# Two-layer sequence block with LRU, Fourier and mLSTM mixers

A Trainium2 kernel in raw Bass, and a series of changes to it. Each change is traced through the code, then its result is given.

The kernel normalises and modulates 1152 tokens, then runs phases that share one SBUF region starting at `zone`; among them `lru` and `fourier` walk the KC = 8 channel blocks of the first layer. Projection weights come in numbered pairs of two slots: the sync queue loads `WRAW`, the scalar engine writes the rounded part `WHI`, the vector engine writes the remainder `WLO`, and the tensor engine multiplies in `project`. The counters `w_loaded`, `w_hi`, `w_lo` and `w_used` order these steps. A wait for a split or a product names the count `pair * 2 + slot + 1`, a wait for a slot to be free names two less, and `w_loaded` counts 16 per pair. In `lru` each block also convolves, multiplies by gate weights in `GW`, runs a scan and stores `YT` to `y_dram`; `outputs` later reads `y_dram` back.

## The inputs

The reference program's inputs, by name, type and shape:

~~~text
x_prompt: float32 [1, 128, 1024]
x_sample: float32 [1, 1024, 1024]
c: float32 [1, 1024]
state_lru: float32 [1, 1, 2, 1024]
state_mlstm_C: float32 [1, 1, 2, 8, 128, 256]
state_mlstm_n: float32 [1, 1, 2, 8, 128]
state_mlstm_m: float32 [1, 1, 2, 8]
c_ctx: float32 [1024]
w_mod: float32 [2, 1024, 3072]
b_mod: float32 [2, 3072]
g_pre: float32 [2, 1024]
g_post: float32 [2, 1024]
w_in_e: float32 [1, 1024, 4096]
conv_w: float32 [1, 4, 1024]
conv_b: float32 [1, 1024]
w_rg: float32 [1, 2, 8, 128, 128]
b_rg: float32 [1, 2, 1024]
w_ig: float32 [1, 2, 8, 128, 128]
b_ig: float32 [1, 2, 1024]
lru_lambda: float32 [1, 2, 1024]
w_four: float32 [1, 8, 128, 128]
b_four: float32 [1, 1024]
w_out_e: float32 [1, 2048, 1024]
w_in_o: float32 [1, 1024, 8224]
b_if: float32 [1, 2, 2, 8]
w_out_o: float32 [1, 2048, 1024]
~~~

## The kernel

This version passes the check below. Parts that the changes do not touch are left out, as marked.

~~~python
import numpy as np
import concourse.bass as bass
from concourse import mybir
F32, F32R = mybir.dt.float32, mybir.dt.float32r
ALU = mybir.AluOpType
ACT = mybir.ActivationFunctionType
ds = bass.ds
P = 128
D = 1024
KC = D // P
NCTX, NLAT = 128, 1024
T = NCTX + NLAT
NT = T // P
NJ, JW = 3, T // 3
H = 8
EPS = 1e-6
GAP = 3
TP = T + GAP
JP = TP // 3
LAT = NCTX + GAP
FFT_A = NLAT // P
TAP, CB, HBR, HBI, NEG, POS, H0 = 0, 4, 5, 6, 7, 8, 9
NPRM = 15
class Chain:
    def __init__(self, eng, sem, base=0):
        self.eng, self.sem, self.base, self.n = eng, sem, base, 0
    def link(self, ins):
        ins.then_inc(self.sem, 1)
        self.n += 1
        self.eng.wait_ge(self.sem, self.base + self.n)
def build(nc, a, out):
    sem = nc.alloc_semaphore
# ... lines 33 to 39 left out
    HHI = sb("h_hi", [P, KC, T], F32R)
    HLO = sb("h_lo", [P, KC, T], F32R)
    WRAW = sb("w_raw", [P, 2, KC * P])
    WHI = sb("w_hi", [P, 2, KC * P], F32R)
    WLO = sb("w_lo", [P, 2, KC * P], F32R)
    IDENT = sb("ident", [P, P])
    ONES = sb("ones", [P, P])
    AM = sb("mod_scale", [P, 2, KC, 2])
    SH = sb("mod_shift", [P, 2, KC, 2])
    GP = sb("mod_gate", [P, 2, KC, 2])
    zone = bottom[0]
    PS = nc.alloc_psum_tensor("psum_groups", [P, 2, 3, 512], F32)
    PX = nc.alloc_psum_tensor("psum_extra", [P, 2, 512], F32)
    y_dram = nc.dram_tensor("y_scratch", (16, P, T), F32).ap()
    x_dram = nc.dram_tensor("x_scratch", (KC, P, T), F32).ap()
    SEGS = ((0, NCTX, 1), (NCTX, T, 0))
    w_loaded = [sem("w_loaded_0"), sem("w_loaded_1")]
    w_hi, w_lo, w_used = sem("w_hi_ready"), sem("w_lo_ready"), sem("w_used")
    def w_load(sp, pair, slot, src):
        if not isinstance(pair, int) or pair >= 1:
            sp.wait_ge(w_lo, pair * 2 + slot - 1)
        sp.dma_start(WRAW[:, slot, :].rearrange("p (k n) -> p k n", k=src.shape[1]), src).then_inc(w_loaded[slot], 16)
    def w_split_hi(act, pair, slot):
        act.wait_ge(w_loaded[slot], (pair + 1) * 16)
        if not isinstance(pair, int) or pair >= 1:
            act.wait_ge(w_used, pair * 2 + slot - 1)
        act.activation(WHI[:, slot, :], WRAW[:, slot, :], ACT.Copy).then_inc(w_hi, 1)
    def w_split_lo(dve, pair, slot):
        dve.wait_ge(w_hi, pair * 2 + slot + 1)
        dve.tensor_tensor(WLO[:, slot, :], WRAW[:, slot, :], WHI[:, slot, :].bitcast(F32), ALU.subtract).then_inc(w_lo, 1)
    def in_tile(w, col):
        return w.rearrange("(k p) n -> p k n", p=P)[:, :, ds(col, P)]
    def project(pe, pair, slot, group, hi, lo, k0=0, start=True, stop=True, ready=None):
        pe.wait_ge(w_lo, pair * 2 + slot + 1)
        for k in range(KC):
# ... lines 75 to 82 left out
    def projected(eng, pair, slot):
        eng.wait_ge(w_used, pair * 2 + slot + 1)
    def out_tile(w, half, col):
        return w.rearrange("(h k p) n -> h p k n", h=2, p=P)[half][:, :, ds(col, P)]
    hhi, hlo = (lambda k: HHI[:, k, :]), (lambda k: HLO[:, k, :])
    def by_bank(ap, w=JW):
        return ap.rearrange("p (j n) -> p j n", n=w)
    norm_zone = [zone]
    XT = sb("xT", [P, KC, T], at=norm_zone)
    TMP = sb("norm_tmp", [P, 2, T], at=norm_zone)
    SQ = sb("squares", [P, 2, T], at=norm_zone)
    RSTD = sb("rstd_rows", [96, JW], at=norm_zone)
# ... lines 95 to 144 left out
    def setup():
        z = list(norm_zone)
        XR = sb("x_rows", [P, 2, D], at=z)
        WM = sb("w_mod_rows", [P, 2, 3 * D], at=z)
        CD = sb("cond", [P, 2, KC], at=z)
        SC = sb("cond_silu", [P, 2, KC], at=z)
        BM = sb("b_mod", [P, 2, 24], at=z)
        GN = sb("norm_gains", [P, 2, 2, KC], at=z)
        MD = sb("mod", [P, 24, 2], at=z)
        ZERO = sb("zeros", [P, 48], at=z)
# ... lines 155 to 199 left out
        def _(pe):
            pe.wait_ge(const_in, 32)
            for t in range(NT):
                pe.wait_ge(x_in[t % 2], 16 * (t // 2 + 1))
                if t >= 2:
                    pe.wait_ge(xT_act if t % 2 else xT_dve, t // 2)
                for k in range(KC):
                    ins = pe.transpose(PS[:, t % 2, k // 4, (k % 4) * P:(k % 4 + 1) * P],
                                       XR[:, t % 2, k * P:(k + 1) * P], IDENT[:])
                ins.then_inc(x_turned, 1)
            def modulation(l):
                if l == 0:
                    pe.wait_ge(zero_ready, 1)
                    pe.wait_ge(cond_ready, 1)
                else:
                    pe.wait_ge(mod_ready, 1)
                pe.matmul(PX[:, 0, 0:48], ONES[:], ZERO[:], start=True, stop=False, skip_group_check=True)
                for k in range(KC):
                    pe.wait_ge(wm_in[k % 2], 16 * ((KC * l + k) // 2 + 1))
                    for j in range(24):
                        ins = pe.matmul(PX[:, 0, 2 * j:2 * j + 2], WM[:, k % 2, j * P:(j + 1) * P], SC[:, :, k],
                                        start=False, stop=k == KC - 1, skip_group_check=True)
                    ins.then_inc(wm_used, 1)
                    if k == KC - 1:
                        pe.wait_ge(wm_used, KC * (l + 1))
                        pe.sem_inc(mod_done, 1)
            stats_pe(pe, 0, SQ)
            modulation(0)
            modulation(1)
        @block.scalar
        def _(act):
            act.wait_ge(cond_in, 32)
            act.activation(SC[:], CD[:], ACT.Tanh, scale=0.5).then_inc(cond_tanh, 1)
            for t in range(1, NT, 2):
                act.wait_ge(x_turned, t + 1)
                act.activation(XT[:, :, t * P:(t + 1) * P],
                               PS[:, 1, 0:2, :].rearrange("p b (k n) -> p (b k) n", n=P), ACT.Copy).then_inc(xT_act, 1)
            act.wait_ge(xT_act, 4)
            act.wait_ge(xT_dve, 5)
            stats_act(act, 0, lambda k: XT[:, k, :], SQ)
            w_split_hi(act, 0, 0)
            act.wait_ge(mod_ready, 1)
            h_act(act, 0, TMP)
        @block.vector
        def _(dve):
            ch = Chain(dve, dve_chain)
            dve.memset(ZERO[:], 0.0).then_inc(zero_ready, 1)
            dve.wait_ge(cond_tanh, 1)
            ch.link(dve.scalar_tensor_tensor(SC[:], SC[:], 1.0, CD[:], ALU.add, ALU.mult))
            dve.tensor_scalar(SC[:], SC[:], 0.5, None, ALU.mult).then_inc(cond_ready, 1)
            for t in range(0, NT, 2):
                dve.wait_ge(x_turned, t + 1)
                dve.tensor_copy(XT[:, :, t * P:(t + 1) * P],
                                PS[:, 0, 0:2, :].rearrange("p b (k n) -> p (b k) n", n=P)).then_inc(xT_dve, 1)
            stats_dve(dve, 0)
            def modulation(l):
                dve.wait_ge(mod_done, l + 1)
                dve.wait_ge(gains_in, 16 * 6)
                ch.link(dve.tensor_tensor(MD[:], PX[:, 0, 0:48].rearrange("p (j c) -> p j c", c=2),
                                          BM[:, l, :].unsqueeze(2).to_broadcast([P, 24, 2]), ALU.add))
                dve.tensor_copy(SH[:, l], MD[:, 0:8, :])
                ch.link(dve.tensor_scalar(AM[:, l], MD[:, 8:16, :], 1.0, None, ALU.add))
                ch.link(dve.tensor_tensor(AM[:, l], AM[:, l], GN[:, 0, l, :].unsqueeze(2).to_broadcast([P, 8, 2]),
                                          ALU.mult))
                dve.tensor_tensor(GP[:, l], MD[:, 16:24, :], GN[:, 1, l, :].unsqueeze(2).to_broadcast([P, 8, 2]),
                                  ALU.mult).then_inc(mod_ready, 1)
            modulation(0)
            w_split_lo(dve, 0, 0)
            dve.wait_ge(xT_act, 4)
            h_dve(dve, 0, lambda k: XT[:, k, :], TMP)
            modulation(1)
# ... lines 271 to 281 left out
    def lru():
        z = [zone]
        PRM = sb("lru_params", [P, KC, NPRM], at=z)
        LAM = sb("lru_lambda", [P, 2, KC], at=z)
        LT = sb("lru_softplus", [P, 3, 2 * KC], at=z)
        GW = sb("gate_weights", [P, 4, P], at=z)
        XA = sb("xa_padded", [P, TP + 3], at=z)
        XC = sb("xa_convolved", [P, TP], at=z)
        GZ = sb("za_silu", [P, T], at=z)
        ZH = sb("za_half", [P, T], at=z)
        T1 = sb("gate_r", [P, 2, TP], at=z)
        T2 = sb("gate_i", [P, 2, TP], at=z)
        A = sb("decay", [P, 2, TP], at=z)
        HT = sb("tanh_then_state", [P, 2, TP], at=z)
        YT = sb("lru_y", [P, T], at=z)
        FIN = sb("lru_final", [P, 2, KC], at=z)
        prm_in, gw_in = sem("lru_params_loaded"), sem("gate_weights_loaded")
        mm = sem("lru_products")
        r_out, i_out, z_out, x_out = sem("r_evacuated"), sem("i_evacuated"), sem("za_evacuated"), sem("xa_evacuated")
        pads, conv, gated, squared, var1, root, y_ready, y_out = (sem(s) for s in (
            "pads_zero", "xa_conv_ready", "za_tanh_ready", "decay_ready", "one_minus_a2_ready", "root_ready",
            "lru_y_ready", "lru_y_stored"))
        lam_exp, prm_ready, fin_out = sem("lambda_exp"), sem("lru_params_ready"), sem("lru_final_stored")
        r_tanh = sem("gate_r_read")
        dve_chain = sem("lru_dve_chain")
        s_in = [sem("lru_lam_abs")]
        block = nc.Block()
        block.__enter__()
        @block.gpsimd
        def _(pool):
            def gate_weights(i):
                for n, w in enumerate((a["w_rg"], a["w_ig"])):
                    pool.dma_start(GW[:, 2 * n:2 * n + 2, :], w[0][:, ds(i, 1)].rearrange("d a p n -> p (d a) n")
                                   ).then_inc(gw_in, 16)
            def store_y(i):
                pool.wait_ge(y_ready, i + 1)
                pool.dma_start(y_dram[ds(i, 1)].rearrange("a p t -> p (a t)"), YT[:]).then_inc(y_out, 16)
            gate_weights(0)
            with pool.Fori(0, KC - 1) as i:
                pool.wait_ge(mm, i * 4 + 4)
                gate_weights(i + 1)
                store_y(i)
            store_y(KC - 1)
            pool.wait_ge(y_out, 16 * KC)
        @block.sync
        def _(sp):
            with nc.allow_non_contiguous_dma("vectors, one element per partition"):
                by_channel = "(k p) -> p k"
                for j in range(4):
                    sp.dma_start(PRM[:, :, TAP + j], a["conv_w"][0, j].rearrange(by_channel, p=P)).then_inc(prm_in, 16)
                sp.dma_start(PRM[:, :, CB], a["conv_b"][0].rearrange(by_channel, p=P)).then_inc(prm_in, 16)
                for d in range(2):
                    for col, src in ((HBR, a["b_rg"][0, d]), (HBI, a["b_ig"][0, d]), (H0, a["state_lru"][0, 0, d])):
                        sp.dma_start(PRM[:, :, 5 * d + col], src.rearrange(by_channel, p=P)).then_inc(prm_in, 16)
                    sp.dma_start(LAM[:, d, :], a["lru_lambda"][0, d].rearrange(by_channel, p=P)).then_inc(prm_in, 16)
            with sp.Fori(0, KC - 1) as i:
                w_load(sp, i + 1, 0, in_tile(a["w_in_e"][0], i * P + P))
                w_load(sp, i + 1, 1, in_tile(a["w_in_e"][0], i * P + P + D))
            for slot in range(2):
                w_load(sp, KC, slot, in_tile(a["w_in_e"][0], (2 + slot) * D))
            sp.wait_ge(y_ready, KC)
            with nc.allow_non_contiguous_dma("final states, one element per partition"):
                for d in range(2):
                    sp.dma_start(out["new_lru"][0, 0, d].rearrange("(k p) -> p k", p=P), FIN[:, d, :]).then_inc(fin_out, 16)
            sp.wait_ge(fin_out, 32)
        @block.tensor
        def _(pe):
            def block_of(i, first):
                if not first:
                    pe.wait_ge(r_out, i * 2)
                project(pe, i, 0, 0, hhi, hlo)
                if not first:
                    pe.wait_ge(i_out, i * 2)
                project(pe, i, 1, 1, hhi, hlo)
                pe.wait_ge(gw_in, i * 32 + 32)
                pe.wait_ge(conv, i + 1)
                for d in range(2):
                    for what in range(2):
                        if what == 0:
                            pe.wait_ge(*((r_out, i * 2 + 1) if d else (x_out, i + 1)))
                        else:
                            pe.wait_ge(*((i_out, i * 2 + 1) if d else (z_out, i + 1)))
                        for j in range(NJ):
                            ins = pe.matmul(PS[:, what, j, 0:JP], GW[:, 2 * what + d, :], XC[:, j * JP:(j + 1) * JP],
                                            start=True, stop=True)
                        ins.then_inc(mm, 1)
            block_of(0, True)
            with pe.Fori(1, KC) as i:
                block_of(i, False)
        def prm(i, col):
            return PRM[:, ds(i, 1), col]
        @block.scalar
        def _(act):
            w_split_hi(act, 0, 1)
            act.wait_ge(prm_in, 16 * 13)
            act.activation(LT[:, 0, :], LAM[:].rearrange("p d k -> p (d k)"), ACT.Abs).then_inc(s_in[0], 1)
            act.wait_ge(s_in[0], 1)
            act.activation(LT[:, 0, :], LT[:, 0, :], ACT.Exp, scale=-1.0).then_inc(lam_exp, 1)
            act.wait_ge(pads, 1)
            act.wait_ge(prm_ready, 1)
            def block_of(i, first):
                projected(act, i, 0)
                if not first:
                    act.wait_ge(conv, i)
                act.activation(XA[:, 2:2 + NCTX], PS[:, 0, 0, 0:NCTX], ACT.Copy)
                act.activation(XA[:, 2 + LAT:2 + JW + GAP], PS[:, 0, 0, NCTX:JW], ACT.Copy)
                act.activation(by_bank(XA[:, 2 + JW + GAP:2 + TP]), PS[:, 0, 1:3, 0:JW], ACT.Copy).then_inc(x_out, 1)
                w_split_hi(act, i + 1, 0)
                projected(act, i, 1)
                if not first:
                    act.wait_ge(y_ready, i)
                act.activation(by_bank(GZ[:]), PS[:, 1, :, 0:JW], ACT.Tanh, scale=0.5)
                act.activation(by_bank(ZH[:]), PS[:, 1, :, 0:JW], ACT.Copy, scale=0.5).then_inc(z_out, 1)
                for d in range(2):
                    act.wait_ge(mm, i * 4 + 1 + 2 * d)
                    act.activation(by_bank(T1[:, d, :], JP), PS[:, 0, :, 0:JP], ACT.Tanh, scale=0.5,
                                   bias=prm(i, HBR + 5 * d)).then_inc(r_out, 1)
                    act.wait_ge(mm, i * 4 + 2 + 2 * d)
                    act.activation(by_bank(T2[:, d, :], JP), PS[:, 1, :, 0:JP], ACT.Tanh, scale=0.5,
                                   bias=prm(i, HBI + 5 * d)).then_inc(i_out, 1)
                    act.wait_ge(r_out, i * 2 + 1 + d)
                    act.activation(A[:, d, :], T1[:, d, :], ACT.Exp, scale=prm(i, NEG + 5 * d),
                                   bias=prm(i, NEG + 5 * d)).then_inc(r_tanh, 1)
                    act.activation(HT[:, d, :], T1[:, d, :], ACT.Tanh, scale=prm(i, POS + 5 * d),
                                   bias=prm(i, POS + 5 * d)).then_inc(r_tanh, 1)
                    act.wait_ge(r_tanh, i * 4 + 2 + 2 * d)
                    act.activation(T1[:, d, :], A[:, d, :], ACT.Square).then_inc(squared, 1)
                w_split_hi(act, i + 1, 1)
                for d in range(2):
                    act.wait_ge(var1, i * 2 + 1 + d)
                    act.activation(T1[:, d, :], T1[:, d, :], ACT.Sqrt, scale=0.25).then_inc(root, 1)
            block_of(0, True)
            with act.Fori(1, KC) as i:
                block_of(i, False)
        @block.vector
        def _(dve):
            ch = Chain(dve, dve_chain)
            dve.memset(XA[:], 0.0).then_inc(pads, 1)
            w_split_lo(dve, 0, 1)
            dve.wait_ge(prm_in, 16 * 13)
            dve.wait_ge(lam_exp, 1)
            log1p(dve, ch, LT[:, 0, :], LT[:, 1, :], LT[:, 2, :])
            lam = LAM[:].rearrange("p d k -> p (d k)")
            ch.link(dve.tensor_scalar(LT[:, 0, :], lam, -1.0, 0.0, ALU.mult, ALU.max))
            ch.link(dve.tensor_tensor(LT[:, 1, :], LT[:, 0, :], LT[:, 1, :], ALU.add))
# ... lines 427 to 429 left out
                dve.tensor_scalar(PRM[:, :, POS + 5 * d], sp_d, 4.0, None, ALU.mult)
                for col in (HBR, HBI):
                    ins = dve.tensor_scalar(PRM[:, :, col + 5 * d], PRM[:, :, col + 5 * d], 0.5, None, ALU.mult)
            ins.then_inc(prm_ready, 1)
            dve.wait_ge(prm_ready, 1)
            before, LINKS = ch.n, 12
            def block_of(i, first):
                dve.wait_ge(x_out, i + 1)
                if not first:
                    dve.wait_ge(mm, i * 4)
                ch.link(dve.tensor_scalar(XC[:], XA[:, 0:TP], prm(i, TAP), prm(i, CB), ALU.mult, ALU.add))
                for j in range(1, 4):
                    ins = dve.scalar_tensor_tensor(XC[:], XA[:, j:j + TP], prm(i, TAP + j), XC[:], ALU.mult, ALU.add)
                    if j < 3:
                        ch.link(ins)
                ins.then_inc(conv, 1)
                w_split_lo(dve, i + 1, 0)
                dve.wait_ge(z_out, i + 1)
                ch.link(dve.scalar_tensor_tensor(GZ[:], GZ[:], 1.0, ZH[:], ALU.add, ALU.mult))
                dve.wait_ge(conv, i + 1)
                for d in range(2):
                    dve.wait_ge(i_out, i * 2 + 1 + d)
                    dve.scalar_tensor_tensor(T2[:, d, :], T2[:, d, :], 1.0, XC[:], ALU.add, ALU.mult)
                    dve.wait_ge(squared, i * 2 + 1 + d)
                    dve.scalar_tensor_tensor(T1[:, d, :], T1[:, d, :], 1.0, HT[:, d, :], ALU.add,
                                             ALU.mult).then_inc(var1, 1)
                w_split_lo(dve, i + 1, 1)
                for d in range(2):
                    dve.wait_ge(root, i * 2 + 1 + d)
                    ch.link(dve.tensor_tensor(T2[:, d, :], T2[:, d, :], T1[:, d, :], ALU.mult))
                    for t0, t1, h0 in ((0, NCTX, 0.0), (LAT, TP, prm(i, H0 + 5 * d))):
                        w = slice(t0, t1) if d == 0 else slice(t1 - 1, None if t0 == 0 else t0 - 1, -1)
                        ins = dve.tensor_tensor_scan(HT[:, d, w], A[:, d, w], T2[:, d, w], h0, op0=ALU.mult, op1=ALU.add)
                    ch.link(ins)
                    dve.tensor_copy(FIN[:, d, ds(i, 1)], HT[:, d, NCTX - 1:NCTX] if d == 0 else HT[:, d, 0:1])
                for n, (t0, t1, p0) in enumerate(((0, NCTX, 0), (NCTX, T, LAT))):
                    ch.link(dve.tensor_tensor(HT[:, 0, p0:p0 + t1 - t0], HT[:, 0, p0:p0 + t1 - t0],
                                              HT[:, 1, p0:p0 + t1 - t0], ALU.add))
                if not first:
                    dve.wait_ge(y_out, i * 16)
                ch.link(dve.tensor_tensor(YT[:, 0:NCTX], HT[:, 0, 0:NCTX], GZ[:, 0:NCTX], ALU.mult))
                ch.link(dve.tensor_tensor(YT[:, NCTX:T], HT[:, 0, LAT:TP], GZ[:, NCTX:T], ALU.mult))
                dve.sem_inc(y_ready, 1)
            block_of(0, True)
            assert ch.n == before + LINKS, ch.n - before
            with dve.Fori(1, KC) as i:
                ch.base, ch.n = before + i * LINKS, 0
                block_of(i, False)
        block.__exit__(None, None, None)
    def fourier():
        z = [zone]
        CH = sb("channel_dft", [P, 2, P], at=z)
        TB = sb("token_dft", [P, 8, 2, P], at=z)
        WF = sb("w_four", [P, 2, P], at=z)
        CW = sb("channel_weights", [P, 2, P], at=z)
        B4 = sb("b_four", [P, KC], at=z)
        XB = sb("xb", [P, T], at=z)
        GZ = sb("zb_silu", [P, T], at=z)
        ZH = sb("zb_half", [P, T], at=z)
        Z = sb("token_major", [P, NT, 2, P], at=z)
        S = sb("butterfly", [P, 2, 4, 2, P], at=z)
        M = sb("butterfly_mid", [P, 4, 2, P], at=z)
        TF = sb("transformed", [P, 8, 2, P], at=z)
        YT = sb("fourier_y", [P, T], at=z)
# ... lines 494 to 496 left out
        f_done, ua_done, ub_done = sem("dft_product"), sem("ua_product"), sem("ub_product")
        xb_out, ua_out, ub_out, zb_out, y_ready, y_out = (sem(s) for s in (
            "xb_ready", "ua_ready", "ub_ready", "zb_ready", "fourier_y_ready", "fourier_y_stored"))
        tf_ready = sem("token_transform_ready")
# ... lines 501 to 505 left out
        def _(sp):
            sp.dma_start(CH[:], a["channel_dft"]).then_inc(table_in, 16)
            sp.dma_start(TB[:], a["token_dft"]).then_inc(table_in, 16)
            with nc.allow_non_contiguous_dma("a vector, one element per partition"):
                sp.dma_start(B4[:], a["b_four"][0].rearrange("(k p) -> p k", p=P)).then_inc(table_in, 16)
            with sp.Fori(0, KC - 1) as i:
                w_load(sp, i + KC + 1, 0, in_tile(a["w_in_e"][0], i * P + P + 2 * D))
                w_load(sp, i + KC + 1, 1, in_tile(a["w_in_e"][0], i * P + P + 3 * D))
                sp.wait_ge(y_ready, i + 1)
                sp.dma_start(y_dram[ds(i + KC, 1)].rearrange("a p t -> p (a t)"), YT[:]).then_inc(y_out, 16)
            for slot in range(2):
                w_load(sp, 2 * KC, slot, out_tile(a["w_out_e"][0], slot, 0))
            sp.wait_ge(y_ready, KC)
            sp.dma_start(y_dram[2 * KC - 1], YT[:]).then_inc(y_out, 16)
            sp.wait_ge(y_out, 16 * KC)
        @block.gpsimd
        def _(pool):
            for slot in range(2):
                pool.dma_start(WF[:, slot, :], a["w_four"][0, slot]).then_inc(wf_in[slot], 16)
            with pool.Fori(0, KC // 2 - 1) as m:
                for slot in range(2):
                    pool.wait_ge(cw_done, m * 2 + 1 + slot)
                    pool.dma_start(WF[:, slot, :], a["w_four"][0][ds(m * 2 + 2 + slot, 1)].rearrange("a p n -> p (a n)")
                                   ).then_inc(wf_in[slot], 16)
        @block.tensor
        def _(pe):
            pe.wait_ge(table_in, 48)
            def channel_weights(m, slot):
# ... lines 534 to 539 left out
                ins.then_inc(cw_done, 1)
            def to_tokens(first, last, bank, done):
                for t in range(first, last):
                    ins = pe.matmul(bank(t - first), XB[:, t * P:(t + 1) * P], CW[:].rearrange("p a n -> p (a n)"),
                                    start=True, stop=True, skip_group_check=True)
                ins.then_inc(done, 1)
            def token_transform(i):
                pe.wait_ge(tf_ready, i + 1)
                pe.wait_ge(zb_out, i + 1)
                for k1 in range(8):
                    for part in range(2):
                        pe.matmul(PS[:, 1, k1 // 4, (k1 % 4) * P:(k1 % 4 + 1) * P], TF[:, k1, part, :],
                                  TB[:, k1, part, :], start=part == 0, stop=part == 1, skip_group_check=True)
                for part in range(2):
                    ins = pe.matmul(PS[:, 1, 2, 0:P], Z[:, 0, part, :], TB[:, 0, part, :],
                                    start=part == 0, stop=part == 1)
                ins.then_inc(f_done, 1)
            def group(i, m, slot, first):
                channel_weights(m, slot)
                if not first:
                    pe.wait_ge(ua_out, i)
                project(pe, i + KC, 0, 0, hhi, hlo)
                if not first:
                    token_transform(i - 1)
                pe.wait_ge(xb_out, i + 1)
                pe.wait_ge(cw_out, m * 2 + slot + 1)
                if not first:
                    pe.wait_ge(ub_out, i)
                to_tokens(0, 6, lambda t: PS[:, 0, t // 2, t % 2 * 256:t % 2 * 256 + 256], ua_done)
                to_tokens(6, 9, lambda t: PX[:, t // 2, t % 2 * 256:t % 2 * 256 + 256], ub_done)
                if not first:
                    pe.wait_ge(y_ready, i)
                project(pe, i + KC, 1, 1, hhi, hlo)
            group(0, 0, 0, True)
            group(1, 0, 1, False)
            with pe.Fori(1, KC // 2) as m:
                for slot in range(2):
                    group(m * 2 + slot, m, slot, False)
            token_transform(KC - 1)
        @block.scalar
        def _(act):
            def group(i, first):
                if not first:
                    w_split_hi(act, i + KC, 1)
                act.wait_ge(cw_done, i + 1)
                if not first:
                    act.wait_ge(ub_done, i)
                act.activation(CW[:].rearrange("p a n -> p (a n)"), PX[:, 1, 256:512], ACT.Copy).then_inc(cw_out, 1)
                projected(act, i + KC, 0)
                act.activation(by_bank(XB[:]), PS[:, 0, :, 0:JW], ACT.Copy).then_inc(xb_out, 1)
                w_split_hi(act, i + KC + 1, 0)
                act.wait_ge(ua_done, i + 1)
                flat = PS[:, 0].rearrange("p b (t r n) -> p (b t) r n", t=2, r=2)
                act.activation(Z[:, 0], flat[:, 0], ACT.Copy, scale=float(np.sqrt(NLAT / NCTX)))
                act.activation(Z[:, 1:6], flat[:, 1:6], ACT.Copy).then_inc(ua_out, 1)
                act.wait_ge(ub_done, i + 1)
                act.activation(Z[:, 6:8], PX[:, 0, :].rearrange("p (t r n) -> p t r n", t=2, r=2), ACT.Copy)
                act.activation(Z[:, 8], PX[:, 1, 0:256].rearrange("p (r n) -> p r n", r=2), ACT.Copy).then_inc(ub_out, 1)
                projected(act, i + KC, 1)
                act.activation(by_bank(GZ[:]), PS[:, 1, :, 0:JW], ACT.Tanh, scale=0.5)
                act.activation(by_bank(ZH[:]), PS[:, 1, :, 0:JW], ACT.Copy, scale=0.5).then_inc(zb_out, 1)
            group(0, True)
            with act.Fori(1, KC) as i:
                group(i, False)
        @block.vector
        def _(dve):
            ch = Chain(dve, dve_chain)
            def tt(o, x, y, op):
                return dve.tensor_tensor(o, x, y, op)
            def eight_points(i):
                add, sub = ALU.add, ALU.subtract
                dve.wait_ge(ub_out, i + 1)
# ... lines 612 to 638 left out
                tt(TF[:, 7, 1], M[:, 2, 1], M[:, 3, 0], add).then_inc(tf_ready, 1)
            def gate(i):
                dve.wait_ge(zb_out, i + 1)
                ch.link(dve.scalar_tensor_tensor(GZ[:], GZ[:], 1.0, ZH[:], ALU.add, ALU.mult))
            def outputs(i, first):
                dve.wait_ge(f_done, i + 1)
                if not first:
                    dve.wait_ge(y_out, i * 16)
                b4 = B4[:, ds(i, 1)]
                by_k1 = "p (k2 k1) -> p k1 k2"
                dve.scalar_tensor_tensor(YT[:, 0:NCTX], PS[:, 1, 2, 0:P], b4, GZ[:, 0:NCTX], ALU.add, ALU.mult)
                ch.link(dve.scalar_tensor_tensor(
                    YT[:, NCTX:T].rearrange(by_k1, k1=8), PS[:, 1, 0:2, :].rearrange("p b (k n) -> p (b k) n", n=P), b4,
                    GZ[:, NCTX:T].rearrange(by_k1, k1=8), ALU.add, ALU.mult))
                dve.sem_inc(y_ready, 1)
            def group(i):
                if not isinstance(i, int) or i:
                    w_split_lo(dve, i + KC, 1)
                if not isinstance(i, int) or i:
                    outputs(i - 1, isinstance(i, int))
                w_split_lo(dve, i + KC + 1, 0)
                eight_points(i)
                gate(i)
            dve.wait_ge(table_in, 48)
            group(0)
            before, LINKS = ch.n, 8
            group(1)
            assert ch.n == before + LINKS, ch.n - before
            with dve.Fori(2, KC) as i:
                ch.base, ch.n = before + (i - 1) * LINKS, 0
                group(i)
            ch.base, ch.n = before + (KC - 1) * LINKS, 0
            outputs(KC - 1, False)
        block.__exit__(None, None, None)
    def outputs(l, w_out, pair0, next_tiles):
        z = [zone]
        YHI = sb(f"y_hi_{l}", [P, 2 * KC, T], F32R, at=z)
        OUT = sb(f"out_{l}", [P, KC, T], at=z)
        z = list(norm_zone)
        ROWS = sb(f"out_rows_{l}", [P, 2, D], at=z)
# ... lines 679 to 690 left out
        def _(sp):
            for q in range(4):
                dst = (HHI if q < 2 else HLO)[:, 4 * (q % 2):4 * (q % 2) + 4, :].bitcast(F32)
                sp.dma_start(dst, y_dram[4 * q:4 * q + 4].rearrange("k p t -> p k t")).then_inc(y_in[q], 16)
            with sp.Fori(0, KC - 1) as o:
                for half in range(2):
                    w_load(sp, o + pair0 + 1, half, out_tile(w_out, half, o * P + P))
            if next_tiles:
                for slot in range(2):
                    w_load(sp, last, slot, next_tiles[slot])
            projected(sp, last - 1, 1)
            sp.dma_start(XT[:], x_dram.rearrange("k p t -> p k t")).then_inc(x_in, 16)
            if l == 0:
                sp.wait_ge(x_ready, KC)
                sp.dma_start(x_dram.rearrange("k p t -> p k t"), XT[:]).then_inc(x_out, 16)
                sp.wait_ge(x_out, 16)
            else:
                for t in range(NT):
                    sp.wait_ge(rows_act if t % 2 else rows_dve, t // 2 + 1)
                    dst = out["y_prompt"][0] if t == 0 else out["y_sample"][0, (t - 1) * P:t * P, :]
                    sp.dma_start(dst, ROWS[:, t % 2, :]).then_inc(row_out[t % 2], 16)
                sp.wait_ge(row_out[0], 16 * 5)
                sp.wait_ge(row_out[1], 16 * 4)
        @block.tensor
        def _(pe):
            def out_block(o, group, free, ready=None):
                if free is not None:
                    pe.wait_ge(out_ready, free)
                for half in range(2):
                    project(pe, o + pair0, half, group, lambda k: YHI[:, k, :], ylo, k0=half * KC,
                            start=half == 0, stop=half == 1, ready=ready)
            out_block(0, 0, None, lambda k: pe.wait_ge(y_lo, k + 1))
            out_block(1, 1, None)
            with pe.Fori(1, KC // 2) as m:
                for b in range(2):
                    out_block(m * 2 + b, b, m * 2 + b - 1)
            stats_pe(pe, 2 * l + 1, SQ)
            if l == 0:
                stats_pe(pe, 2, SQ)
            else:
                for t in range(NT):
                    if t == 0:
                        pe.wait_ge(x_ready, KC)
                    else:
                        if t >= 2:
                            pe.wait_ge(rows_act if t % 2 else rows_dve, t // 2)
                    for k in range(KC):
                        ins = pe.transpose(PS[:, t % 2, k // 4, (k % 4) * P:(k % 4 + 1) * P],
                                           XT[:, k, t * P:(t + 1) * P], IDENT[:])
                    ins.then_inc(turned, 1)
        @block.scalar
        def _(act):
            for k in range(2 * KC):
# ... lines 744 to 746 left out
                if k == 3:
                    w_split_hi(act, pair0, 1)
            def evacuate(o, group):
                projected(act, o + pair0, 1)
                act.activation(OUT[:, ds(o, 1), :].rearrange("p a (j n) -> p (a j) n", n=JW), PS[:, group, :, 0:JW],
                               ACT.Copy).then_inc(out_ready, 1)
            def out_block(o, group):
                w_split_hi(act, o + pair0 + 1, 0)
                w_split_hi(act, o + pair0 + 1, 1)
                evacuate(o, group)
# ... lines 757 to 810 left out
    ROWS_N = 40
    head_zone = [zone]
    TOK = sb("token_scalars", [P, 3, 2, H, NT], at=head_zone)
    DEC = sb("chunk_decay", [P, 2, H, NT], at=head_zone)
    rows_dram = nc.dram_tensor("gate_rows", (2, 2, H, T), F32).ap()
    dec_dram = nc.dram_tensor("decay_rows", (2, H, NT), F32).ap()
    def gates():
        z = list(head_zone)
        GWR = sb("gate_w_raw", [P, KC * P], at=z)
        GWH = sb("gate_w_hi", [P, KC * P], F32R, at=z)
        GWL = sb("gate_w_lo", [P, KC * P], F32R, at=z)
        G = sb("gate_products", [P, T], at=z)
# ... lines 823 to 825 left out
        MP, ME, DR, NM = (sb("chunk_" + n, [ROWS_N, NT], at=z) for n in ("m_before", "m_end", "decay", "m_new"))
# ... lines 827 to 838 left out
        def _(sp):
            sp.dma_start(GWR[:].rearrange("p (k n) -> p k n", k=KC),
                         in_tile(a["w_in_o"][0], a["w_in_o"].shape[2] - P)).then_inc(gw_in, 16)
            sp.dma_start(RST[:], a["reset"]).then_inc(small_in, 16)
            sp.wait_ge(cleared, 1)
# ... lines 844 to 850 left out
            for d, r in parts:
                for n, dst in enumerate((IG, FG)):
                    first = P - 4 * H + (2 * d + n) * H
                    sp.dma_start(dst[r:r + H, :], G[first:first + H, :]).then_inc(moved, 16)
            sp.wait_ge(neg_ready, 1)
            for d, r in parts:
# ... lines 857 to 869 left out
        def _(pe):
            pe.wait_ge(gw_lo, 1)
            for k in range(KC):
                for m, (w, h) in enumerate(((GWH, HHI), (GWH, HLO), (GWL, HHI))):
                    for j in range(NJ):
                        ins = pe.matmul(PS[:, 0, j, 0:JW], w[:, k * P:(k + 1) * P], h[:, k, j * JW:(j + 1) * JW],
                                        start=k == 0 and m == 0, stop=k == KC - 1 and m == 2)
            ins.then_inc(product, 1)
            pe.wait_ge(exps_ready, 4)
            for q, rows in enumerate((A, E, WK)):
                for c in range(NT):
                    ins = pe.transpose(PS[:, 1, q, c * ROWS_N:(c + 1) * ROWS_N], rows[:, c * P:(c + 1) * P],
                                       IDENT[0:ROWS_N, 0:ROWS_N])
            ins.then_inc(turned, 1)
        @block.scalar
        def _(act):
            act.wait_ge(gw_in, 16)
            act.activation(GWH[:], GWR[:], ACT.Copy).then_inc(gw_hi, 1)
            act.wait_ge(product, 1)
            act.activation(by_bank(G[96:128, :]), PS[96:128, 0, :, 0:JW], ACT.Copy).then_inc(rows_sb, 1)
            act.wait_ge(f_ready, 1)
            act.activation(E[:], FG[:], ACT.Abs).then_inc(f_abs, 1)
            act.wait_ge(f_abs, 1)
            act.activation(E[:], E[:], ACT.Exp, scale=-1.0).then_inc(exp_ready, 1)
            act.wait_ge(args_ready, 1)
            act.activation(WI[:], WI[:], ACT.Exp).then_inc(exps_ready, 1)
            act.activation(E[:], S2[:], ACT.Exp, scale=-1.0).then_inc(exps_ready, 1)
            act.activation(WK[:], WK[:], ACT.Exp).then_inc(exps_ready, 1)
            act.activation(DR[:], DR[:], ACT.Exp).then_inc(exps_ready, 1)
# ... lines 899 to 955 left out
    DK, DV = P, 2 * P
    DV1 = DV + 1
    QCOL, KCOL, VCOL, OCOL, ZCOL = 0, D, 2 * D, 4 * D, 6 * D
    PAIR0 = 3 * KC
    def mlstm():
        z = list(head_zone)
        QT = sb("q_t", [P, 2, T], at=z)
        KT = sb("k_t", [P, 2, T], at=z)
        V = sb("v_rows", [P, 2, NT, DV1], at=z)
        G = sb("out_gate", [P, 2, 2 * T], at=z)
        DM = sb("decay_matrix", [P, 2, T], at=z)
        QW = sb("q_carry", [P, 2, T], at=z)
        KW = sb("k_rows", [P, 2, T], at=z)
        HS = sb("h_rows", [P, NT, DV], at=z)
        TO = sb("o_tanh", [P, T], at=z)
        TZ = sb("z_tanh", [P, T], at=z)
        C = sb("state", [P, 2, DV1], at=z)
        CC = sb("context_state", [P, 2, DV1], at=z)
        MK = sb("causal", [P, 2, P], at=z)
        TK = sb("head_scalars", [P, 3, 2, NT], at=z)
        DC = sb("head_decay", [P, 2, NT], at=z)
        R = sb("inverse_den", [P, 2], at=z)
        BANK = [PS[:, 1, 0], PS[:, 1, 1], PS[:, 1, 2], PX[:, 0], PX[:, 1]]
        NUM, KV = BANK[0:2], BANK[3:5]
        KS_BANK = [BANK[2], BANK[3], BANK[4], BANK[0], BANK[1], BANK[2]]
        ROUNDS = [(0, 4), (4, 8), (8, 9)]
# ... lines 982 to 1020 left out
        def _(sp):
            sp.dma_start(MK[:], a["causal"]).then_inc(mask_in, 16)
            def context_state(h):
                sp.wait_ge(c_ready, h * 8 + 1)
                with nc.allow_non_contiguous_dma("normalisers, one element per partition"):
                    for d in range(2):
                        sp.dma_start(out["new_C"][0, 0, d, ds(h, 1)].rearrange("h k v -> k (h v)"),
                                     CC[:, d, 0:DV]).then_inc(cc_out, 16)
                        sp.dma_start(out["new_n"][0, 0, d, ds(h, 1)].rearrange("h k -> k h"),
                                     CC[:, d, DV:DV1]).then_inc(cc_out, 16)
            def store_y(h, p):
                sp.wait_ge(post_out, h * 5 + 5)
                sp.dma_start(y_dram[ds(h * 2, 2)].rearrange("b p t -> p b t"),
                             G[:, p, :].rearrange("p (b t) -> p b t", b=2)).then_inc(y_out, 16)
            def body(j, p, project_it, ml, post, last=False):
                if ml:
                    h = j - 1
# ... lines 1038 to 1064 left out
            store_y(H - 1, (H - 1) % 2)
            sp.wait_ge(y_out, 16 * H)
            sp.wait_ge(cc_out, 64 * H)
            sp.wait_ge(mask_in, 16)
        @block.tensor
        def _(pe):
# ... lines 1071 to 1097 left out
            def step(h, q, s, post):
# ... lines 1099 to 1122 left out
                ins.then_inc(num_done, 1)
            def values(j, first, last, done):
                for k in range(KC):
                    half, kk = divmod(k, 4)
# ... lines 1127 to 1139 left out
                if done is not None:
                    ins.then_inc(done, 1)
            def body(j, p, project_it, ml, post, last=False):
                h, q = j - 1, 1 - p
                def job(n):
# ... lines 1145 to 1170 left out
        def _(act):
            def body(j, p, project_it, ml, post, last=False):
                if project_it:
                    w_split_hi(act, *pair(j, 1))
# ... lines 1175 to 1181 left out
                for n in range(8):
# ... lines 1183 to 1197 left out
                    else:
                        b = (n - 5) // 2
                        if b == 0 and post:
                            act.wait_ge(y_out, j * 16 - 16)
                        act.activation(by_bank(TZ[:]), group, ACT.Tanh, scale=0.5).then_inc(z_ready, 1)
                        ins = act.activation(by_bank(G[:, p, b * T:(b + 1) * T]), group, ACT.Copy, scale=0.25)
                    ins.then_inc(evacuated, 1)
# ... lines 1205 to 1208 left out
        def _(dve):
# ... lines 1210 to 1253 left out
            def step(h, s, post):
# ... lines 1255 to 1283 left out
                ins.then_inc(num_out, 1)
            def gate(j, p, b):
                dve.wait_ge(evacuated, j * 8 + 6 + 2 * b)
                g = G[:, p, b * T:(b + 1) * T]
                ch.link(dve.scalar_tensor_tensor(g, TZ[:], 1.0, g, ALU.add, ALU.mult))
                dve.scalar_tensor_tensor(g, TO[:], 1.0, g, ALU.add, ALU.mult).then_inc(g_ready, 1)
            def body(j, p, project_it, ml, post, last=False):
                h = j - 1
                def split(n):
# ... lines 1293 to 1321 left out
            LINKS = 59
# ... lines 1323 to 1355 left out
INS = ["x_prompt", "x_sample", "c", "state_lru", "state_mlstm_C", "state_mlstm_n", "state_mlstm_m", "c_ctx", "w_mod",
       "b_mod", "g_pre", "g_post", "w_in_e", "conv_w", "conv_b", "w_rg", "b_rg", "w_ig", "b_ig", "lru_lambda",
       "w_four", "b_four", "w_out_e", "w_in_o", "b_if", "w_out_o"]
OUTS = [("y_prompt", (1, NCTX, D)), ("y_sample", (1, NLAT, D)), ("new_lru", (1, 1, 2, D)),
        ("new_C", (1, 1, 2, H, 128, 256)), ("new_n", (1, 1, 2, H, 128)), ("new_m", (1, 1, 2, H))]
def kernel(**inputs):
# ... lines 1362 to 1366 left out
    a = {n[3:]: nc.dram_tensor(n, x.shape, mybir.dt.from_np(x.dtype), kind="ExternalInput").ap()
         for n, x in arrays.items()}
    out = {n: nc.dram_tensor(n, shape, F32, kind="ExternalOutput").ap() for n, shape in OUTS}
# ... lines 1370 to 1373 left out
~~~

## The check

Each version is built for the chip and then run in the instruction-level simulator with its race detector on. The run must end, and the outputs must be finite and agree with the reference within bounds. A version can fail by a data race (a PSUM bank conflict among them), a semaphore race, a deadlock, NaN or inf, wrong values, a read of memory that it has not written, or a refusal by the build. The simulator fills memory that was never written with NaN and refuses most reads of bytes that still belong to an earlier tile.

## Change 1, to the kernel above

~~~diff
--- before.py
+++ after.py
@@ -307,22 +307,9 @@
         s_in = [sem("lru_lam_abs")]
         block = nc.Block()
         block.__enter__()
-        @block.gpsimd
-        def _(pool):
-            def gate_weights(i):
-                for n, w in enumerate((a["w_rg"], a["w_ig"])):
-                    pool.dma_start(GW[:, 2 * n:2 * n + 2, :], w[0][:, ds(i, 1)].rearrange("d a p n -> p (d a) n")
-                                   ).then_inc(gw_in, 16)
-            def store_y(i):
-                pool.wait_ge(y_ready, i + 1)
-                pool.dma_start(y_dram[ds(i, 1)].rearrange("a p t -> p (a t)"), YT[:]).then_inc(y_out, 16)
-            gate_weights(0)
-            with pool.Fori(0, KC - 1) as i:
-                pool.wait_ge(mm, i * 4 + 4)
-                gate_weights(i + 1)
-                store_y(i)
-            store_y(KC - 1)
-            pool.wait_ge(y_out, 16 * KC)
+        def gate_weights(sp, i):
+            sp.dma_start(GW[:, 0:2, :], a["w_rg"][0][:, ds(i, 1)].rearrange("d a p n -> p (d a) n")).then_inc(gw_in, 16)
+            sp.dma_start(GW[:, 2:4, :], a["w_ig"][0][:, ds(i, 1)].rearrange("d a p n -> p (d a) n")).then_inc(gw_in, 16)
         @block.sync
         def _(sp):
             with nc.allow_non_contiguous_dma("vectors, one element per partition"):
@@ -334,15 +321,22 @@
                     for col, src in ((HBR, a["b_rg"][0, d]), (HBI, a["b_ig"][0, d]), (H0, a["state_lru"][0, 0, d])):
                         sp.dma_start(PRM[:, :, 5 * d + col], src.rearrange(by_channel, p=P)).then_inc(prm_in, 16)
                     sp.dma_start(LAM[:, d, :], a["lru_lambda"][0, d].rearrange(by_channel, p=P)).then_inc(prm_in, 16)
+            gate_weights(sp, 0)
             with sp.Fori(0, KC - 1) as i:
                 w_load(sp, i + 1, 0, in_tile(a["w_in_e"][0], i * P + P))
                 w_load(sp, i + 1, 1, in_tile(a["w_in_e"][0], i * P + P + D))
+                sp.wait_ge(mm, i * 4 + 4)
+                gate_weights(sp, i + 1)
+                sp.wait_ge(y_ready, i + 1)
+                sp.dma_start(y_dram[ds(i, 1)].rearrange("a p t -> p (a t)"), YT[:]).then_inc(y_out, 16)
             for slot in range(2):
                 w_load(sp, KC, slot, in_tile(a["w_in_e"][0], (2 + slot) * D))
             sp.wait_ge(y_ready, KC)
+            sp.dma_start(y_dram[KC - 1], YT[:]).then_inc(y_out, 16)
             with nc.allow_non_contiguous_dma("final states, one element per partition"):
                 for d in range(2):
                     sp.dma_start(out["new_lru"][0, 0, d].rearrange("(k p) -> p k", p=P), FIN[:, d, :]).then_inc(fin_out, 16)
+            sp.wait_ge(y_out, 16 * KC)
             sp.wait_ge(fin_out, 32)
         @block.tensor
         def _(pe):
@@ -372,7 +366,6 @@
             return PRM[:, ds(i, 1), col]
         @block.scalar
         def _(act):
-            w_split_hi(act, 0, 1)
             act.wait_ge(prm_in, 16 * 13)
             act.activation(LT[:, 0, :], LAM[:].rearrange("p d k -> p (d k)"), ACT.Abs).then_inc(s_in[0], 1)
             act.wait_ge(s_in[0], 1)
@@ -380,6 +373,7 @@
             act.wait_ge(pads, 1)
             act.wait_ge(prm_ready, 1)
             def block_of(i, first):
+                w_split_hi(act, i, 1)
                 projected(act, i, 0)
                 if not first:
                     act.wait_ge(conv, i)
@@ -406,7 +400,6 @@
                                    bias=prm(i, POS + 5 * d)).then_inc(r_tanh, 1)
                     act.wait_ge(r_tanh, i * 4 + 2 + 2 * d)
                     act.activation(T1[:, d, :], A[:, d, :], ACT.Square).then_inc(squared, 1)
-                w_split_hi(act, i + 1, 1)
                 for d in range(2):
                     act.wait_ge(var1, i * 2 + 1 + d)
                     act.activation(T1[:, d, :], T1[:, d, :], ACT.Sqrt, scale=0.25).then_inc(root, 1)
@@ -417,7 +410,6 @@
         def _(dve):
             ch = Chain(dve, dve_chain)
             dve.memset(XA[:], 0.0).then_inc(pads, 1)
-            w_split_lo(dve, 0, 1)
             dve.wait_ge(prm_in, 16 * 13)
             dve.wait_ge(lam_exp, 1)
             log1p(dve, ch, LT[:, 0, :], LT[:, 1, :], LT[:, 2, :])
@@ -434,6 +426,7 @@
             dve.wait_ge(prm_ready, 1)
             before, LINKS = ch.n, 12
             def block_of(i, first):
+                w_split_lo(dve, i, 1)
                 dve.wait_ge(x_out, i + 1)
                 if not first:
                     dve.wait_ge(mm, i * 4)
@@ -453,7 +446,6 @@
                     dve.wait_ge(squared, i * 2 + 1 + d)
                     dve.scalar_tensor_tensor(T1[:, d, :], T1[:, d, :], 1.0, HT[:, d, :], ALU.add,
                                              ALU.mult).then_inc(var1, 1)
-                w_split_lo(dve, i + 1, 1)
                 for d in range(2):
                     dve.wait_ge(root, i * 2 + 1 + d)
                     ch.link(dve.tensor_tensor(T2[:, d, :], T2[:, d, :], T1[:, d, :], ALU.mult))
@@ -579,8 +571,7 @@
         @block.scalar
         def _(act):
             def group(i, first):
-                if not first:
-                    w_split_hi(act, i + KC, 1)
+                w_split_hi(act, i + KC, 1)
                 act.wait_ge(cw_done, i + 1)
                 if not first:
                     act.wait_ge(ub_done, i)
@@ -652,8 +643,7 @@
                     GZ[:, NCTX:T].rearrange(by_k1, k1=8), ALU.add, ALU.mult))
                 dve.sem_inc(y_ready, 1)
             def group(i):
-                if not isinstance(i, int) or i:
-                    w_split_lo(dve, i + KC, 1)
+                w_split_lo(dve, i + KC, 1)
                 if not isinstance(i, int) or i:
                     outputs(i - 1, isinstance(i, int))
                 w_split_lo(dve, i + KC + 1, 0)
~~~

The change moves the gate-weight loads and `YT` stores of `lru` from the gpsimd queue to the sync queue, and moves each slot-1 weight split to the start of the block that uses it. Two things are to be checked: whether the `w_lo`, `mm` and `y_ready` waits on the sync queue form no cycle, and whether the `w_hi` and `w_lo` counts keep pair-and-slot order into `fourier`.

In trip `i` the sync queue first issues both loads of pair `i + 1`, awaiting `w_lo` at `2i + 1` and `2i + 2`. Those counts are the splits of (`i`, 0), made one block earlier, and (`i`, 1), which now opens block `i`. Only then does the queue await `mm` at `i * 4 + 4`. Block `i`'s products need `gw_in` at `i * 32 + 32`, which `gate_weights(sp, 0)` or trip `i - 1` supplies. `y_ready` at `i + 1` needs `w_split_lo(dve, i + 1, 0)`, whose raw weights are already requested; for block 7 that load stands after the loop, before the wait for `KC`. Each wait therefore depends on transfers issued earlier on the queue, and no circle forms.

The scalar engine raises `w_hi` to 1 for (0, 0) in `setup`. Block `i` raises it to `2i + 2` for (`i`, 1) and `2i + 3` for (`i + 1`, 0), ending at 17 for (8, 0). `fourier` opens with (8, 1) at 18, then (9, 0) at 19. The vector engine splits in the same order, so every wait at `pair * 2 + slot + 1` names its own split.

Verdict: it passes the check.

Result: the version passed the check.

## Change 2, on top of change 1

~~~diff
--- before.py
+++ after.py
@@ -336,7 +336,6 @@
             with nc.allow_non_contiguous_dma("final states, one element per partition"):
                 for d in range(2):
                     sp.dma_start(out["new_lru"][0, 0, d].rearrange("(k p) -> p k", p=P), FIN[:, d, :]).then_inc(fin_out, 16)
-            sp.wait_ge(y_out, 16 * KC)
             sp.wait_ge(fin_out, 32)
         @block.tensor
         def _(pe):
~~~

The change removes `sp.wait_ge(y_out, 16 * KC)` from the end of the sync queue's part of `lru`, leaving the wait on `fin_out`. Two things are to be checked: whether the last store has finished reading `YT` before `fourier` writes buffers placed over it in `zone`, and whether `y_dram[KC - 1]` has been written before `outputs` loads it.

`sp.dma_start(y_dram[KC - 1], YT[:])` precedes the two `FIN` stores on the sync queue. All three move 128 partitions, so each uses all 16 DMA engines. The Trainium skill's page "DMA: Bandwidth & Descriptors" states that an engine consumes its ring in order and that its semaphore increment lands only after every earlier write of that engine. With `fin_out` at 32, all 16 engines have posted behind their share of the `YT` store, so that store has landed and its source has been read. Counting shapes in declaration order, each rounded up to 32 bytes, `YT` of `lru` starts 14568 floats into `zone`. Of the `fourier` buffers printed, only its own `YT`, at 13704 to 14856, reaches that far. The vector engine writes it after `dve.wait_ge(table_in, 48)`, and sync issues those table loads after the `fin_out` wait.

`outputs` reads `y_dram[KC - 1]` in the load with `q` = 1, on the same sync queue, issued behind the same wait. The block is in DRAM by then. Stores 0 to 6 were awaited by the vector engine as `y_out` at 112 before `y_ready` reached 8.

Verdict: it passes the check.

Result: the version passed the check.

## Change 3, on top of change 1

~~~diff
--- before.py
+++ after.py
@@ -321,7 +321,6 @@
                     for col, src in ((HBR, a["b_rg"][0, d]), (HBI, a["b_ig"][0, d]), (H0, a["state_lru"][0, 0, d])):
                         sp.dma_start(PRM[:, :, 5 * d + col], src.rearrange(by_channel, p=P)).then_inc(prm_in, 16)
                     sp.dma_start(LAM[:, d, :], a["lru_lambda"][0, d].rearrange(by_channel, p=P)).then_inc(prm_in, 16)
-            gate_weights(sp, 0)
             with sp.Fori(0, KC - 1) as i:
                 w_load(sp, i + 1, 0, in_tile(a["w_in_e"][0], i * P + P))
                 w_load(sp, i + 1, 1, in_tile(a["w_in_e"][0], i * P + P + D))
~~~

The change removes the call `gate_weights(sp, 0)` that stands before the sync queue's loop in `lru`, and keeps the call `gate_weights(sp, i + 1)` inside the loop. Two things are to be checked: whether `gw_in` reaches the count `i * 32 + 32` that the tensor engine awaits in each block, and whether `GW` holds block `i`'s weights when that block's products read it.

`gate_weights` issues two DMAs of 16 each on `gw_in`. The only calls left stand inside `with sp.Fori(0, KC - 1) as i:`, behind `sp.wait_ge(mm, i * 4 + 4)`. In block 0 the tensor engine runs both projections and then meets `pe.wait_ge(gw_in, i * 32 + 32)`, which asks for 32 while the count is 0. The sync queue has issued both loads of pair 1 and stands in trip 0, awaiting `mm` at 4. Every `mm` increment follows the `gw_in` wait in the tensor engine's program, so `mm` stays 0 and the first `gate_weights` call is never issued.

The other engines stop behind these two. The scalar engine raises `x_out` and `z_out`, then awaits `mm` at 1. The vector engine finishes the convolution and `GZ`, then awaits `i_out` at 1.

`GW` carries a second fault: the loop loads indices 1 to 7, so block 0's weights are never fetched. The matmuls that would read them stand after the unmet wait, so the run stops before they issue.

Verdict: it deadlocks.

Result: the version deadlocked.

~~~text
DeadlockException: Deadlock detected!
simulate(): machine quiescent with 29 timeline(s) still parked — deadlock:
  core 0 I-1071: parked on SemWait { wait: SyncWait { sync_type: semaphore, id: 135, ant_name: Some("gate_weights_loaded"), wait_mode: sem_ge_imm, wait_value: Some(32), wait_reg: None }, receive_overhead_ns: 12 }
  core 0 I-12695: parked on SemWait { wait: SyncWait { sync_type: semaphore, id: 136, ant_name: Some("lru_products"), wait_mode: sem_ge_reg, wait_value: None, wait_reg: Some("SP_tmp_894") }, receive_overhead_ns: 0 }
  core 0 I-12874: parked on DeviceAcquire { device: Engine { engine: Activation, component: WAIT_STAGE }, role: OTHER, parts: DeviceParts { mask: 65535, mode: 0 } }
[cut]
~~~

## Change 4, on top of change 2

~~~diff
--- before.py
+++ after.py
@@ -365,6 +365,7 @@
             return PRM[:, ds(i, 1), col]
         @block.scalar
         def _(act):
+            w_split_hi(act, 0, 1)
             act.wait_ge(prm_in, 16 * 13)
             act.activation(LT[:, 0, :], LAM[:].rearrange("p d k -> p (d k)"), ACT.Abs).then_inc(s_in[0], 1)
             act.wait_ge(s_in[0], 1)
@@ -372,7 +373,6 @@
             act.wait_ge(pads, 1)
             act.wait_ge(prm_ready, 1)
             def block_of(i, first):
-                w_split_hi(act, i, 1)
                 projected(act, i, 0)
                 if not first:
                     act.wait_ge(conv, i)
@@ -570,7 +570,8 @@
         @block.scalar
         def _(act):
             def group(i, first):
-                w_split_hi(act, i + KC, 1)
+                if not first:
+                    w_split_hi(act, i + KC, 1)
                 act.wait_ge(cw_done, i + 1)
                 if not first:
                     act.wait_ge(ub_done, i)
@@ -642,7 +643,8 @@
                     GZ[:, NCTX:T].rearrange(by_k1, k1=8), ALU.add, ALU.mult))
                 dve.sem_inc(y_ready, 1)
             def group(i):
-                w_split_lo(dve, i + KC, 1)
+                if not isinstance(i, int) or i:
+                    w_split_lo(dve, i + KC, 1)
                 if not isinstance(i, int) or i:
                     outputs(i - 1, isinstance(i, int))
                 w_split_lo(dve, i + KC + 1, 0)
~~~

The change has the scalar engine call `w_split_hi(act, 0, 1)` once before the blocks of `lru` instead of per block, and omits the slot-1 splits from `fourier`'s first group on both engines. Two things are to be checked: whether pair `KC`'s slot 1 is split before `project` reads it, and whether each `w_split_lo` in `lru` awaits a `w_hi` count raised for its own pair and slot.

In `lru` the vector engine splits slot 1 of pairs 0 to 7, and `fourier`'s first group now splits none; its later groups begin at pair 9. No call splits pair 8's slot 1, which `project` reads in that group. That fault lies in `fourier`, and `lru` stops sooner.

`w_hi` is 1 after `setup`, 2 after (0, 1), 3 after block 0's (1, 0) and 4 after block 1's (2, 0). In block 1, `w_split_lo(dve, 1, 1)` awaits 4, is released by (2, 0), and subtracts pair 0's `WHI` from pair 1's `WRAW`. That value is wrong, but outputs are compared only once the run ends. `w_lo` becomes 4.

Next `w_split_lo(dve, 2, 0)` awaits `w_hi` at 5. The fifth increment is (3, 0) in the scalar engine's block 2, but that engine is still in block 1, awaiting `var1` at 3. The third `var1` increment stands behind the vector engine's blocked split. The tensor engine enters block 2 and parks in `project` for pair 2, slot 0, awaiting `w_lo` at 5 with 4 present. The circle is closed.

Verdict: it deadlocks.

Result: the version deadlocked.

~~~text
DeadlockException: Deadlock detected!
simulate(): machine quiescent with 44 timeline(s) still parked — deadlock:
  core 0 I-1099: parked on DeviceAcquire { device: Engine { engine: PE, component: WAIT_STAGE }, role: OTHER, parts: DeviceParts { mask: 65535, mode: 0 } }
  core 0 I-1099: parked on SemWait { wait: SyncWait { sync_type: semaphore, id: 103, ant_name: Some("w_lo_ready"), wait_mode: sem_ge_reg, wait_value: None, wait_reg: Some("PE_tmp_1096") }, receive_overhead_ns: 29 }
  core 0 I-1100: parked on DeviceAcquire { device: Engine { engine: PE, component: WAIT_STAGE }, role: OTHER, parts: DeviceParts { mask: 65535, mode: 0 } }
  core 0 I-1101: parked on DeviceAcquire { device: Engine { engine: PE, component: WAIT_STAGE }, role: OTHER, parts: DeviceParts { mask: 65535, mode: 0 } }
[cut]
~~~

## Change 5, on top of change 1

~~~diff
--- before.py
+++ after.py
@@ -340,12 +340,10 @@
             sp.wait_ge(fin_out, 32)
         @block.tensor
         def _(pe):
-            def block_of(i, first):
-                if not first:
-                    pe.wait_ge(r_out, i * 2)
+            with pe.Fori(0, KC) as i:
+                pe.wait_ge(r_out, i * 2)
                 project(pe, i, 0, 0, hhi, hlo)
-                if not first:
-                    pe.wait_ge(i_out, i * 2)
+                pe.wait_ge(i_out, i * 2)
                 project(pe, i, 1, 1, hhi, hlo)
                 pe.wait_ge(gw_in, i * 32 + 32)
                 pe.wait_ge(conv, i + 1)
@@ -359,9 +357,6 @@
                             ins = pe.matmul(PS[:, what, j, 0:JP], GW[:, 2 * what + d, :], XC[:, j * JP:(j + 1) * JP],
                                             start=True, stop=True)
                         ins.then_inc(mm, 1)
-            block_of(0, True)
-            with pe.Fori(1, KC) as i:
-                block_of(i, False)
         def prm(i, col):
             return PRM[:, ds(i, 1), col]
         @block.scalar
@@ -372,18 +367,16 @@
             act.activation(LT[:, 0, :], LT[:, 0, :], ACT.Exp, scale=-1.0).then_inc(lam_exp, 1)
             act.wait_ge(pads, 1)
             act.wait_ge(prm_ready, 1)
-            def block_of(i, first):
+            with act.Fori(0, KC) as i:
                 w_split_hi(act, i, 1)
                 projected(act, i, 0)
-                if not first:
-                    act.wait_ge(conv, i)
+                act.wait_ge(conv, i)
                 act.activation(XA[:, 2:2 + NCTX], PS[:, 0, 0, 0:NCTX], ACT.Copy)
                 act.activation(XA[:, 2 + LAT:2 + JW + GAP], PS[:, 0, 0, NCTX:JW], ACT.Copy)
                 act.activation(by_bank(XA[:, 2 + JW + GAP:2 + TP]), PS[:, 0, 1:3, 0:JW], ACT.Copy).then_inc(x_out, 1)
                 w_split_hi(act, i + 1, 0)
                 projected(act, i, 1)
-                if not first:
-                    act.wait_ge(y_ready, i)
+                act.wait_ge(y_ready, i)
                 act.activation(by_bank(GZ[:]), PS[:, 1, :, 0:JW], ACT.Tanh, scale=0.5)
                 act.activation(by_bank(ZH[:]), PS[:, 1, :, 0:JW], ACT.Copy, scale=0.5).then_inc(z_out, 1)
                 for d in range(2):
@@ -403,9 +396,6 @@
                 for d in range(2):
                     act.wait_ge(var1, i * 2 + 1 + d)
                     act.activation(T1[:, d, :], T1[:, d, :], ACT.Sqrt, scale=0.25).then_inc(root, 1)
-            block_of(0, True)
-            with act.Fori(1, KC) as i:
-                block_of(i, False)
         @block.vector
         def _(dve):
             ch = Chain(dve, dve_chain)
@@ -425,11 +415,11 @@
             ins.then_inc(prm_ready, 1)
             dve.wait_ge(prm_ready, 1)
             before, LINKS = ch.n, 12
-            def block_of(i, first):
+            with dve.Fori(0, KC) as i:
+                ch.base, ch.n = before + i * LINKS, 0
                 w_split_lo(dve, i, 1)
                 dve.wait_ge(x_out, i + 1)
-                if not first:
-                    dve.wait_ge(mm, i * 4)
+                dve.wait_ge(mm, i * 4)
                 ch.link(dve.tensor_scalar(XC[:], XA[:, 0:TP], prm(i, TAP), prm(i, CB), ALU.mult, ALU.add))
                 for j in range(1, 4):
                     ins = dve.scalar_tensor_tensor(XC[:], XA[:, j:j + TP], prm(i, TAP + j), XC[:], ALU.mult, ALU.add)
@@ -457,16 +447,11 @@
                 for n, (t0, t1, p0) in enumerate(((0, NCTX, 0), (NCTX, T, LAT))):
                     ch.link(dve.tensor_tensor(HT[:, 0, p0:p0 + t1 - t0], HT[:, 0, p0:p0 + t1 - t0],
                                               HT[:, 1, p0:p0 + t1 - t0], ALU.add))
-                if not first:
-                    dve.wait_ge(y_out, i * 16)
+                dve.wait_ge(y_out, i * 16)
                 ch.link(dve.tensor_tensor(YT[:, 0:NCTX], HT[:, 0, 0:NCTX], GZ[:, 0:NCTX], ALU.mult))
                 ch.link(dve.tensor_tensor(YT[:, NCTX:T], HT[:, 0, LAT:TP], GZ[:, NCTX:T], ALU.mult))
                 dve.sem_inc(y_ready, 1)
-            block_of(0, True)
-            assert ch.n == before + LINKS, ch.n - before
-            with dve.Fori(1, KC) as i:
-                ch.base, ch.n = before + i * LINKS, 0
-                block_of(i, False)
+                assert ch.n == LINKS, ch.n
         block.__exit__(None, None, None)
     def fourier():
         z = [zone]
@@ -642,21 +627,27 @@
                     YT[:, NCTX:T].rearrange(by_k1, k1=8), PS[:, 1, 0:2, :].rearrange("p b (k n) -> p (b k) n", n=P), b4,
                     GZ[:, NCTX:T].rearrange(by_k1, k1=8), ALU.add, ALU.mult))
                 dve.sem_inc(y_ready, 1)
-            def group(i):
+            def group(i, first):
                 w_split_lo(dve, i + KC, 1)
-                if not isinstance(i, int) or i:
-                    outputs(i - 1, isinstance(i, int))
+                if not first:
+                    outputs(i - 1, False)
                 w_split_lo(dve, i + KC + 1, 0)
                 eight_points(i)
                 gate(i)
             dve.wait_ge(table_in, 48)
-            group(0)
-            before, LINKS = ch.n, 8
-            group(1)
-            assert ch.n == before + LINKS, ch.n - before
-            with dve.Fori(2, KC) as i:
+            w_split_lo(dve, KC, 1)
+            w_split_lo(dve, KC + 1, 0)
+            eight_points(0)
+            gate(0)
+            LINKS, before = 8, ch.n
+            with dve.Fori(1, KC) as i:
                 ch.base, ch.n = before + (i - 1) * LINKS, 0
-                group(i)
+                w_split_lo(dve, i + KC, 1)
+                outputs(i - 1, False)
+                w_split_lo(dve, i + KC + 1, 0)
+                eight_points(i)
+                gate(i)
+                assert ch.n == LINKS, ch.n
             ch.base, ch.n = before + (KC - 1) * LINKS, 0
             outputs(KC - 1, False)
         block.__exit__(None, None, None)
~~~

The change folds the separately written first block of `lru` into loops from 0 on three engines, and writes `fourier`'s vector group 0 inline with a loop from 1. Two things are to be checked: whether each wait that a first pass now makes can be met by its semaphore's count at that point, and whether `ch.base` and `LINKS` match the `dve_chain` increments in every pass.

With `i` = 0 the waits that the first block used to skip become `r_out`, `i_out`, `conv`, `y_ready`, `mm` and `y_out` at 0, since each threshold is a multiple of `i`. `w_split_hi(act, i, 1)` now receives a loop variable and awaits `w_used` at `pair * 2 + slot - 1` = 0. `w_split_hi(act, i + 1, 0)` asks for 1, as it did with the integer pair 1. In `fourier`, `outputs(i - 1, False)` at `i` = 1 awaits `y_out` at 0. A count of 0 is always met, and the thresholds of later passes are unchanged.

An `lru` pass links three times for `XC`, once for `GZ`, twice for each of two directions, twice for the sums and twice for `YT`: 12, equal to `LINKS`. `ch.base` is `before + i * LINKS`, so pass 0 starts at the count left by the parameter code. In `fourier`, `before` is taken after group 0, pass `i` starts at `before + (i - 1) * LINKS`, and the in-loop assert fixes 8 links. Seven passes add 56, which is the `(KC - 1) * LINKS` used for the final `outputs`.

Verdict: it passes the check.

Result: the version passed the check.
